# A change to a kernel

A Trainium2 kernel in raw Bass. Each change is traced through the code before it is run; then its result is given, and at the end why.

## The inputs

From the reference program:

~~~python
D_MODEL = 1024
BATCH = 1
SEQ = 256
DEPTH = 1
D_MIX = D_MODEL
D_ATTN = D_MIX // 2
HEAD_DIM_ATTN = 64
N_HEADS_ATTN = D_ATTN // HEAD_DIM_ATTN
D_MLSTM = D_MIX - D_ATTN
HEAD_DIM_MLSTM = 128
N_HEADS_MLSTM = D_MLSTM // HEAD_DIM_MLSTM
IN_SPLITS = (D_ATTN, 2 * D_ATTN, 3 * D_ATTN, 3 * D_ATTN + D_MLSTM, 3 * D_ATTN + 2 * D_MLSTM,
             3 * D_ATTN + 3 * D_MLSTM, 3 * D_ATTN + 3 * D_MLSTM + N_HEADS_MLSTM)
D_IN = 3 * D_ATTN + 3 * D_MLSTM + 2 * N_HEADS_MLSTM
DILATED_BRANCHES = ((128, 1), (512, 4), (2048, 16))
MAX_WINDOW = 2048
Q_BLOCK = 128
CONV_K = 4
MLSTM_CHUNK = 64
N_EXPERTS = 32
TOP_K = 4
D_FF = D_MODEL
SWIGLU_LIMIT = 7.0
SWIGLU_ALPHA = 1.702
EXPERT_BLOCK = 128
EPS = 1e-6
kernel_name = 'hybrid_dilated_attn_mlstm_moe'
_drawn_inputs = setup_inputs
def setup_inputs(seed: int = 0) -> dict:
    key = jax.random.key(seed)
    ks = jax.random.split(key, 20)
    def nrm(k, shape, scale):
        return scale * jax.random.normal(k, shape, jnp.float32)
    L = DEPTH
    return {
        'x': nrm(ks[0], (BATCH, SEQ, D_MODEL), 1.0),
        'norm1_g': 1.0 + nrm(ks[1], (L, D_MODEL), 0.1),
        'w_in': nrm(ks[2], (L, D_MODEL, D_IN), D_MODEL ** -0.5),
        'q_norm_g': 1.0 + nrm(ks[3], (L, HEAD_DIM_ATTN), 0.1),
        'k_norm_g': 1.0 + nrm(ks[4], (L, HEAD_DIM_ATTN), 0.1),
        'conv_w': nrm(ks[5], (L, CONV_K, D_MLSTM), CONV_K ** -0.5),
        'conv_b': nrm(ks[6], (L, D_MLSTM), 0.02),
        'w_mq': nrm(ks[7], (L, N_HEADS_MLSTM, HEAD_DIM_MLSTM, HEAD_DIM_MLSTM), HEAD_DIM_MLSTM ** -0.5),
        'w_mk': nrm(ks[8], (L, N_HEADS_MLSTM, HEAD_DIM_MLSTM, HEAD_DIM_MLSTM), HEAD_DIM_MLSTM ** -0.5),
        'b_igate': nrm(ks[9], (L, N_HEADS_MLSTM), 0.1),
        'b_fgate': jnp.linspace(3.0, 6.0, N_HEADS_MLSTM)[None, :] + nrm(ks[10], (L, N_HEADS_MLSTM), 0.1),
        'mh_norm_g': 1.0 + nrm(ks[11], (L, N_HEADS_MLSTM, HEAD_DIM_MLSTM), 0.1),
        'w_out': nrm(ks[12], (L, D_MIX, D_MODEL), D_MIX ** -0.5),
        'norm2_g': 1.0 + nrm(ks[13], (L, D_MODEL), 0.1),
        'w_router': nrm(ks[14], (L, D_MODEL, N_EXPERTS), D_MODEL ** -0.5),
        'b_router': nrm(ks[15], (L, N_EXPERTS), 0.01),
        'w_gate_up': nrm(ks[16], (L, N_EXPERTS, D_MODEL, 2 * D_FF), D_MODEL ** -0.5),
        'b_gate_up': nrm(ks[17], (L, N_EXPERTS, 2 * D_FF), 0.02),
        'w_down': nrm(ks[18], (L, N_EXPERTS, D_FF, D_MODEL), D_FF ** -0.5),
        'b_down': nrm(ks[19], (L, N_EXPERTS, D_MODEL), 0.02),
    }
def setup_inputs(seed=0):
    import zlib
    import numpy as np
    out = dict(_drawn_inputs(seed))
    spreads = {}
    factors = {'b_igate': 64.0, 'b_gate_up': 5.54, 'b_down': 6.461}
    for name, (base, spread) in spreads.items():
        noise = np.random.default_rng([zlib.crc32(name.encode()), seed]).standard_normal(out[name].shape)
        drawn = base * np.exp(spread * noise) if base else spread * noise
        out[name] = __import__('jax').numpy.asarray(drawn.astype(out[name].dtype))
    for name, factor in factors.items():
        out[name] = (out[name] * factor).astype(out[name].dtype)
    return out
~~~

## The kernel

This version passes the check below. Parts that the changes do not touch are left out, as marked.

~~~python
from contextlib import ExitStack
import numpy as np
import concourse.bass as bass
from concourse import mybir
F32 = mybir.dt.float32
BF16 = mybir.dt.bfloat16
I32 = mybir.dt.int32
U32 = mybir.dt.uint32
ALU = mybir.AluOpType
ACT = mybir.ActivationFunctionType
AX = mybir.AxisListType
P = 128
SEQ = 256
D = 1024
T = SEQ // P
KD = D // P
HALF = D // 2
BANK = 512
HA, DA = 8, 64
HM, DM = 4, 128
TAPS = 4
NE, TOPK = 32, 4
FF = D
CAP = 64
ACC = (2, 3, 4, 5)
TURN = (0, 1, 6, 7)
RUN = 2
DRUN = 4
GUN = KD // RUN
DN = KD // DRUN
KINDS = GUN + DN
PIECES = 12
PIECE = RUN * 2 * FF
LAP = 2
LAPS = 14
LAST = NE - 1 - LAP * LAPS
LOADS_A_LAP = KINDS * LAP // PIECES
TINT = (1, 0)
PAIRS = HA // 2
ROUNDS = SEQ // CAP
LIMIT, ALPHA = 7.0, 1.702
EPS = 1e-6
MASKED = -1e30
TAKEN = 1000.0
SW = P + SEQ
WINS = 4
WARM = (5, 4)
RANK = (ACC[2], 6)
ROWS_AT = (7, ACC[3])
# ... lines 50 to 59 left out
def tint(n):
    return TINT[(n - 1) % LAP]
LOAD_ORDER = [(n, k) for n in range(NE - 2) for k in range(KINDS)] + [(n, k) for n in (NE - 2, NE - 1) for k in range(GUN)] \
    + [(n, GUN + c) for n in (NE - 2, NE - 1) for c in range(DN)]
TURN_OF = {nk: i for i, nk in enumerate(LOAD_ORDER)}
def piece_of(n, k):
    return TURN_OF[n, k] % PIECES
def loads_before(n, k):
    return TURN_OF[n, k] // PIECES
IN_HALVES = (piece_of(2, 0), piece_of(2, 1), piece_of(2, GUN))
PIECE_LOADS = [len(range(s, KINDS * NE, PIECES)) + (s in IN_HALVES) for s in range(PIECES)]
def layer_kernel(nc, x, norm1_g, w_in, q_norm_g, k_norm_g, conv_w, conv_b, w_mq, w_mk, b_igate, b_fgate,
                 mh_norm_g, w_out, norm2_g, w_router, b_router, w_gate_up, b_gate_up, w_down, b_down,
                 attn_bias, out):
    with ExitStack() as ctx:
        def sb(name, shape, dt=F32):
            return ctx.enter_context(nc.sbuf_tensor(name, shape, dt))
        def sem(name):
            return ctx.enter_context(nc.semaphore(name))
        ring = sb("ring", [P, PIECES * PIECE])
        def gu_half(s):
            return ring[:, s * PIECE:(s + 1) * PIECE].rearrange("p (j n) -> p j n", j=RUN)
        def down_piece(s):
            return ring[:, s * PIECE:(s + 1) * PIECE].rearrange("p (k n) -> p k n", k=DRUN)
        win = ring[:, 0:4 * PIECE].rearrange("p (b k n) -> p b k n", b=WINS, k=KD)
        wout = [ring[:, s * PIECE:(s + 1) * PIECE].rearrange("p (k n) -> p k n", k=4) for s in (8, 10)]
# ... lines 86 to 92 left out
        PADW = SEQ + TAPS - 1
# ... lines 94 to 119 left out
        mix_flat = ring[:, 11 * PIECE + KD * SEQ:12 * PIECE]
        mix_t = mix_flat.rearrange("p (k n) -> p k n", k=KD)
        rows_i, rows_f, rows_l, rows_b, ones_r = (mix_flat[0:HM, i * SEQ:(i + 1) * SEQ] for i in range(5))
        late = sb("late", [P, 2 * BANK])
        om = late[:, :].rearrange("p (t n) -> p t n", t=T)
        bdn = late[:, 0:BANK]
        act_t = late[:, 0:BANK]
        y_sb = late[:, BANK:2 * BANK]
        xe_flat = sb("xe_t", [P, BANK])
        xe_t = xe_flat[:, :].rearrange("p (k n) -> p k n", k=KD)
        last_t = xe_flat[:, :]
        slot_i = xe_flat[:, 0:2 * CAP].bitcast(I32)
        expert_i = xe_flat[:, 2 * CAP:2 * CAP + NE].bitcast(I32)
        s_sb = sb("s_sb", [P, len(TINT), SEQ])
        gate_t = s_sb[:, 1, 0:P]
        bgu = sb("bgu", [P, BANK])
        row_of = sb("row_of", [P, CAP])
        pickg = sb("pickg", [P, T, 2 * CAP])
# ... lines 138 to 144 left out
        part_t = gate_buf[:, T * TOPK * NE:T * TOPK * NE + T * P].rearrange("p (t n) -> p t n", t=T)
        sig_buf = sb("sig_g", [P, BANK])
        sig_g = sig_buf[:, :]
        rows_a = sig_buf[0:HM, 0:SEQ]
        squares = sig_buf[:, :]
        if_parts = sig_buf[:, SEQ:2 * SEQ]
        up_buf = sb("up_c", [P, BANK])
# ... lines 152 to 155 left out
        qkg = sb("qkg", [P, 2])
        ident = sb("ident", [P, P])
        ones = sb("ones", [P, P])
        before = s_sb[:, 0, 0:P]
        slot = sb("slot", [P, 2 * CAP])
        expert_no = sb("expert_no", [P, NE])
        vec = sb("vec", [P, ROWS])
# ... lines 163 to 181 left out
        gate = sb("gate", [P, T, NE])
        pos = sb("pos", [P, T, NE])
# ... lines 184 to 186 left out
        bank = [ctx.enter_context(nc.psum_tensor(f"bank{i}", [P, BANK], F32)) for i in range(8)]
# ... lines 188 to 197 left out
        ld_bdn = sem("ld_bdn")
        ld_piece = [sem(f"ld_piece{s}") for s in range(PIECES)]
        ld_last = sem("ld_last")
        ld_bgu = sem("ld_bgu")
        pool_step = sem("pool_step")
        consts = sem("consts")
        dve_step = sem("dve_step")
# ... lines 205 to 217 left out
        z_xm = sem("z_xm")
        z_if = sem("z_if")
        z_v = sem("z_v")
        z_fill = sem("z_fill")
# ... lines 222 to 283 left out
        gates_ready = sem("gates_ready")
        ranks = sem("ranks")
        gate_turned = sem("gate_turned")
        bank6_read = sem("bank6_read")
        pmax_ready = sem("pmax_ready")
        pmax_turned = sem("pmax_turned")
        flag_ready = sem("flag_ready")
        pos_ready = sem("pos_ready")
        picked = sem("picked")
        picked_t0 = sem("picked_t0")
        gathered_q0 = sem("gathered_q0")
        xr_other = sem("xr_other")
        xe_early = sem("xe_early")
# ... lines 297 to 301 left out
        gu_used = sem("gu_used")
        gu_row_used = sem("gu_row_used")
        d_rows_used = sem("d_rows_used")
# ... lines 305 to 311 left out
        slots_turned = sem("slots_turned")
# ... lines 313 to 315 left out
        d_used = sem("d_used")
        y_spread = sem("y_spread")
# ... lines 318 to 321 left out
        BLOCKS = [0, HALF, 3 * HALF, 2 * HALF, 4 * HALF, 5 * HALF]
        def overflow(eng):
            eng.wait_ge(flag_ready, 1)
            return eng.value_load(flag[0:1, 0:1], min_val=0, max_val=1)
        block = ctx.enter_context(nc.Block())
        @block.sync
        def _(sp):
            def load_gu(e, h, s):
                sp.dma_start(gu_half(s), w_gate_up[0, e, h * RUN * P:(h + 1) * RUN * P, :].rearrange("(p j) n -> p j n", j=RUN))\
                    .then_inc(ld_piece[s], 16)
            def load_d(e, c, s, halves=False):
                rows = w_down[0, e, c * DRUN * P:(c + 1) * DRUN * P, :].rearrange("(p j) n -> p j n", j=DRUN)
                if halves:
                    sp.dma_start(down_piece(s)[:, 0:DRUN // 2, :], rows[:, 0:DRUN // 2, :]).then_inc(ld_piece[s], 16)
                    sp.dma_start(down_piece(s)[:, DRUN // 2:DRUN, :], rows[:, DRUN // 2:DRUN, :]).then_inc(ld_last, 16)
                else:
                    sp.dma_start(down_piece(s), rows).then_inc(ld_piece[s], 16)
            def load_win(b):
                sp.dma_start(win[:, b % WINS, :, :], w_in0[:, :, BLOCKS[b]:BLOCKS[b] + HALF]).then_inc(ld_win[b], 16)
# ... lines 341 to 370 left out
            for b in (4, 5):
                sp.wait_ge(z_q, 2 * (b - WINS) + 2)
                load_win(b)
            for b, used, n in ((2, z_xm, 2), (3, z_v, 2), (0, z_fill, 2)):
                sp.wait_ge(used, n)
                load_gu(0, b, b)
                if b == 2:
                    for i in range(4):
                        sp.dma_start(bgu[i * NE:(i + 1) * NE, :], b_gate_up[0, :, i * BANK:(i + 1) * BANK]).then_inc(ld_bgu, 16)
            sp.wait_ge(qkm, 4)
            load_d(0, 0, 4)
            sp.wait_ge(z_fill, 4)
            load_gu(0, 1, 1)
            sp.wait_ge(mix_a, 4)
# ... lines 385 to 392 left out
            sp.wait_ge(mix_m, HM)
            for g in range(2 * T):
                sp.dma_start(bdn[g * NE:(g + 1) * NE, :], b_down[0, :, (g % 2) * BANK:(g % 2 + 1) * BANK]).then_inc(ld_bdn, 16)
            sp.wait_ge(mixed, 4)
            load_d(1, 0, 10)
            sp.wait_ge(logit_parts, T)
            load_d(1, 1, 11)
            def free_of(base, n, k):
                at = TURN_OF[n, k] - PIECES
                m, was = LOAD_ORDER[at]
                if was >= GUN:
                    return d_used, DN * base + DN * m + was - GUN + 1
                return gu_used, GUN * base + GUN * m + was + 1
            def next_gu(base, far, n):
                for h in range(GUN):
                    used, count = free_of(base, n, h)
                    sp.wait_ge(used, count + (GUN if used is gu_used else DN) * far)
                    load_gu(far + n, h, piece_of(n, h))
            def next_d(base, far, n):
                for c in range(DN):
                    used, count = free_of(base, n, GUN + c)
                    sp.wait_ge(used, count + (GUN if used is gu_used else DN) * far)
                    load_d(far + n, c, piece_of(n, GUN + c), n == NE - 1 and c == DN - 1)
            def third(base, round_no):
                n = 2
                for h in range(2):
                    s = piece_of(n, h)
                    rows = w_gate_up[0, n, h * RUN * P:(h + 1) * RUN * P, :].rearrange("(p j) n -> p j n", j=RUN)
                    sp.wait_ge(gu_row_used, 2 * round_no + h + 1)
                    sp.dma_start(gu_half(s)[:, 0:1, :], rows[:, 0:1, :]).then_inc(ld_piece[s], 16)
                    sp.wait_ge(gu_used, GUN * base + h + 1)
                    sp.dma_start(gu_half(s)[:, 1:RUN, :], rows[:, 1:RUN, :]).then_inc(ld_piece[s], 16)
                for h in range(2, GUN):
                    sp.wait_ge(gu_used, GUN * base + h + 1)
                    load_gu(n, h, piece_of(n, h))
                s = piece_of(n, GUN)
                rows = w_down[0, n, 0:DRUN * P, :].rearrange("(p j) n -> p j n", j=DRUN)
                sp.wait_ge(d_rows_used, round_no + 1)
                sp.dma_start(down_piece(s)[:, 0:DRUN // 2, :], rows[:, 0:DRUN // 2, :]).then_inc(ld_piece[s], 16)
                sp.wait_ge(d_used, DN * base + 1)
                sp.dma_start(down_piece(s)[:, DRUN // 2:DRUN, :], rows[:, DRUN // 2:DRUN, :]).then_inc(ld_piece[s], 16)
                sp.wait_ge(d_used, DN * base + DN)
                load_d(n, 1, piece_of(n, GUN + 1))
            def weights(base, round_no):
                third(base, round_no)
                with sp.Fori(0, LAP * (LAPS - 1), LAP) as far:
                    for n in range(3, 3 + LAP):
                        next_gu(base, far, n)
                        next_d(base, far, n)
                for n in range(3 + LAP * (LAPS - 1), NE - 2):
                    next_gu(base, 0, n)
                    next_d(base, 0, n)
                next_gu(base, 0, NE - 2)
                next_gu(base, 0, NE - 1)
                next_d(base, 0, NE - 2)
                next_d(base, 0, NE - 1)
            weights(0, 0)
            more = overflow(sp)
            with sp.If(more > 0):
                with sp.Fori(1, ROUNDS) as r:
# ... lines 453 to 456 left out
                            load_gu(n, h, piece_of(n, h))
                        for c in range(DN):
                            load_d(n, c, piece_of(n, GUN + c))
                    weights(base, r)
            for t in range(T):
                for c in range(2):
                    sp.wait_ge(x_final, 2 * t + c + 1)
                    sp.dma_start(out[0, t * P:(t + 1) * P, c * BANK:(c + 1) * BANK],
                                 xres[:, t, c * BANK:(c + 1) * BANK]).then_inc(stored, 16)
            sp.wait_ge(stored, 16 * 2 * T)
        @block.gpsimd
# ... lines 468 to 498 left out
        def _(act_e):
# ... lines 500 to 650 left out
            def gathered_rows(n, dst):
                act.wait_ge(gathered, n + 1)
                act.activation(dst, bank[7][:, :], ACT.Copy).then_inc(xr_ready, 1)
            act.preload_act_table_set("sigmoid_and_others")
            act.wait_ge(gathered_q0, 1)
            act.activation(up_c[:, 0:SEQ], bank[ROWS_AT[0]][:, 0:SEQ], ACT.Copy).then_inc(xr_ready, 1)
            act.wait_ge(gate_turned, 1)
            act.activation(gate_t, bank[6][:, 0:P], ACT.Copy).then_inc(bank6_read, 1)
            def slots(n, u, src):
                act.wait_ge(slots_turned, n + 1)
                act.activation(s_sb[:, u, :], src[:, 0:SEQ], ACT.Copy).then_inc(slots_ready, 1)
            def sigmoid(n):
                act.wait_ge(gate_cut, n + 1)
                act.activation(sig_g, gate_c, ACT.Sigmoid, scale=ALPHA).then_inc(sig_ready, 1)
            def turned(n, dst, src):
                act.wait_ge(act_turned, n + 1)
                act.activation(dst, src[:, :], ACT.Copy).then_inc(act_t_ready, 1)
            def down(n, src=bank[6]):
                act.wait_ge(d_used, DN * n + DN)
                act.wait_ge(y_spread, n + 1)
                act.activation(y_sb, src[:, :], ACT.Copy).then_inc(bank6_read, 1)
            def expert(n, u):
                slots(n, u, bank[6])
                sigmoid(n)
                gathered_rows(n + 1, y_sb)
                turned(n, act_t, bank[6])
                down(n)
            def experts(base):
                expert(base, tint(0))
                with act.Fori(0, LAPS) as lap:
                    for j in range(1, 1 + LAP):
                        expert(base + LAP * lap + j, tint(j))
                for n in range(NE - LAST, NE - 2):
                    expert(base + n, tint(n))
                n = NE - 2
                slots(base + n, tint(n), bank[6])
                sigmoid(base + n)
                gathered_rows(base + n + 1, y_sb)
                turned(base + n, act_t, bank[6])
                sigmoid(base + n + 1)
                slots(base + n + 1, tint(n + 1), bank[7])
                turned(base + n + 1, last_t, bank[7])
                down(base + n)
                down(base + n + 1, bank[0])
            experts(0)
            more = overflow(act)
            with act.If(more > 0):
                with act.Fori(1, ROUNDS) as r:
# ... lines 699 to 701 left out
        def _(dve):
            steps = [0]
            def step(ins):
                steps[0] += 1
                ins.then_inc(dve_step, 1)
            def settle():
                dve.wait_ge(dve_step, steps[0])
# ... lines 709 to 896 left out
            def take_half(t, at):
                return dve.tensor_scalar(pick[:, t, :], slot[:, 0:CAP], at, rs2[:, t:t + 1], ALU.is_equal, ALU.mult)
            def take(e):
                for t in range(T):
                    ins = take_half(t, pos[:, t, bass.ds(e, 1)])
                ins.then_inc(picked, 1)
            for t in range(T):
                dve.wait_ge(ranks, t + 1)
                take_half(t, bank[RANK[t]][:, 0:1]).then_inc((picked_t0, picked)[t], 1)
            for t in range(T):
                dve.tensor_copy(pos[:, t, :], bank[RANK[t]][:, 0:NE]).then_inc(pos_ready, 1)
            dve.wait_ge(top_exp, T)
            step(dve.reciprocal(gsum[:, :], gsum[:, :]))
            settle()
# ... lines 911 to 945 left out
            def experts(base, flagged=None):
                dve.wait_ge(xr_turned, base + 1)
                if flagged:
                    gained(0, RUN).then_inc(xe_early, 1)
                    gained(RUN, 2 * RUN).then_inc(xe_ready, 1)
                    flagged()
                else:
                    gained().then_inc(xe_ready, 1)
                with dve.Fori(0, NE - 1) as e:
                    expert(e, base + e)
                expert(NE - 1, base + NE - 1, last=True)
            def any_left():
                dve.wait_ge(pos_ready, T)
                dve.tensor_reduce(pmax[:, :], pos[:, :, :], AX.XY, ALU.max).then_inc(pmax_ready, 1)
                dve.wait_ge(gates_ready, 1)
                dve.wait_ge(pmax_turned, 1)
# ... lines 962 to 966 left out
            with dve.If(more > 0):
                with dve.Fori(1, ROUNDS) as r:
                    base = r * NE
                    dve.wait_ge(pickg_ready, base)
                    dve.wait_ge(picked, base)
                    dve.tensor_scalar(pos[:, :, :], pos[:, :, :], -float(CAP), None, ALU.add).then_inc(moved, 1)
                    dve.wait_ge(moved, r)
                    dve.wait_ge(brow_used, base)
# ... lines 975 to 983 left out
        def _(pe):
# ... lines 985 to 1249 left out
            pe.matmul(bank[RANK[1]][:, 0:NE], before, mask[:, 1, :], start=False, stop=True).then_inc(ranks, 1)
            def tinted(base, lap, n):
                pe.wait_ge(gu_read, base + LAP * lap + n + 1)
                biased()
            def gather_first():
                for t in range(T):
                    pe.wait_ge((picked_t0, picked)[t], 1)
                    for q in range(2):
                        for c in range(2):
                            at = c * BANK + q * SEQ
                            mm = pe.matmul(bank[ROWS_AT[q]][c * CAP:(c + 1) * CAP, 0:SEQ], pick[:, t, :], xres[:, t, at:at + SEQ],
                                           start=(t == 0), stop=(t == T - 1), skip_group_check=True)
                        if t == T - 1:
                            mm.then_inc((gathered_q0, gathered)[q], 1)
            def gather(n):
                pe.wait_ge(picked, n + 1)
                for t in range(T):
                    for c in range(2):
                        mm = pe.matmul(bank[7][c * CAP:(c + 1) * CAP, :], pick[:, t, :], xres[:, t, c * BANK:(c + 1) * BANK],
                                       start=(t == 0), stop=(t == T - 1), skip_group_check=True)
                mm.then_inc(gathered, 1)
            def turn_rows(n, src, first=False):
                pe.wait_ge(xr_ready, n + 1)
                runs = src.rearrange("p (q m j) -> p q j m", q=2, j=RUN)
                for b in range(2 * RUN):
                    if first and b == RUN:
                        pe.wait_ge(xr_other, 1)
                    mm = pe.transpose(bank[7][:, b * P:(b + 1) * P], runs[:, b // RUN, b % RUN, :], ident[:, :])
                mm.then_inc(xr_turned, 1)
            def start_sum(t):
                if t == 0:
                    pe.wait_ge(ld_bdn, 16 * 2 * T)
                    pe.wait_ge(bank6_read, 1)
                    pe.wait_ge(x1_ready, 4)
                    pe.wait_ge(top_max, T)
                    pe.wait_ge(flag_ready, 1)
                for g in (2 * t, 2 * t + 1):
                    mm = pe.matmul(bank[ACC[g]][:, :], gate_t[g * NE:(g + 1) * NE, :],
                                   bdn[g * NE:(g + 1) * NE, :], start=True, stop=False, skip_group_check=True)
                if t == T - 1:
                    mm.then_inc(y_spread, 1)
            def spread(n, u, t, done=None):
                pe.wait_ge(bank6_read, n + 2)
                for c in range(2):
                    if done and c:
                        mm.then_inc(done, 1)
                    mm = pe.matmul(bank[ACC[2 * t + c]][:, :], s_sb[c * CAP:(c + 1) * CAP, u, t * P:(t + 1) * P],
                                   y_sb[c * CAP:(c + 1) * CAP, :], start=False, stop=False, skip_group_check=True)
                if done:
                    mm.then_inc(done, 1)
                elif t == T - 1:
                    mm.then_inc(y_spread, 1)
            def turn_gates():
                pe.wait_ge(gates_ready, 1)
                for g in range(2 * T):
                    mm = pe.matmul(bank[6][g * NE:(g + 1) * NE, 0:P], gate[:, g // 2, :], ident[:, :], start=True, stop=True,
                                   skip_group_check=True)
                mm.then_inc(gate_turned, 1)
                pe.wait_ge(pmax_ready, 1)
                pe.transpose(bank[ACC[3]][0:1, 0:P], pmax[:, :], ident[:, :]).then_inc(pmax_turned, 1)
            def gate_up(base, lap, n, round_no, first=False):
                now = base + LAP * lap + n
                if n:
                    tinted(base, lap, n)
                if first:
                    pe.wait_ge(xe_early, 1)
                else:
                    pe.wait_ge(xe_ready, now + 1)
                for k in range(KD):
                    if first and k == RUN:
                        pe.wait_ge(xe_ready, 1)
                    if first and k == 2 * RUN:
                        turn_gates()
                    s = piece_of(n, k // RUN)
                    w = gu_half(s)
                    if k % RUN == 0:
                        halves = int(n >= 2 and s in IN_HALVES)
                        pe.wait_ge(ld_piece[s], 16 * (PIECE_LOADS[s] * round_no + LOADS_A_LAP * lap + loads_before(n, k // RUN) + halves) + 16)
                    for h in range(2):
                        for c in range(2):
                            at = h * FF + c * BANK
                            mm = pe.matmul(bank[h][c * CAP:(c + 1) * CAP, :], xe_t[:, k, :], w[:, k % RUN, at:at + BANK],
                                           start=False, stop=(k == KD - 1), skip_group_check=True)
                    if n == 0 and k in (0, RUN):
                        mm.then_inc(gu_row_used, 1)
                    if k % RUN == RUN - 1:
                        mm.then_inc(gu_used, 1)
            def turn_slots(now, dst):
                pe.wait_ge(pickg_ready, now + 1)
                for t in range(T):
                    mm = pe.transpose(dst[:, t * P:(t + 1) * P], pickg[:, t, :], ident[:, :])
                mm.then_inc(slots_turned, 1)
            def turn_act(now, dst):
                pe.wait_ge(act_ready, now + 1)
                pe.wait_ge(slots_ready, now + 1)
                act_runs = up_c.rearrange("p (m j) -> p j m", j=DRUN)
                for j in range(DRUN):
                    mm = pe.transpose(dst[:, j * P:(j + 1) * P], act_runs[:, j, :], ident[:, :])
                mm.then_inc(act_turned, 1)
            def down(now, lap, n, round_no, turned, dst=bank[6], ks=range(KD)):
                pe.wait_ge(act_t_ready, now + 1)
                for k in ks:
                    s = piece_of(n, GUN + k // DRUN)
                    w = down_piece(s)
                    if k % DRUN == 0:
                        halves = int(n >= 2 and s in IN_HALVES)
                        pe.wait_ge(ld_piece[s], 16 * (PIECE_LOADS[s] * round_no + LOADS_A_LAP * lap + loads_before(n, GUN + k // DRUN) + halves) + 16)
                    if n == NE - 1 and k == KD - DRUN // 2:
                        pe.wait_ge(ld_last, 16 * round_no + 16)
                    at = (k % DRUN) * P + (k // DRUN) * CAP
                    for c in range(2):
                        mm = pe.matmul(dst[c * CAP:(c + 1) * CAP, :], turned[:, at:at + CAP], w[:, k % DRUN, c * BANK:(c + 1) * BANK],
                                       start=(k == 0), stop=(k == KD - 1), skip_group_check=True)
                    if n == 0 and k == DRUN // 2 - 1:
                        mm.then_inc(d_rows_used, 1)
                    if k % DRUN == DRUN - 1:
                        mm.then_inc(d_used, 1)
            def expert(base, lap, n, round_no, meanwhile=None):
                now = base + LAP * lap + n
                gate_up(base, lap, n, round_no, meanwhile is not None)
                pe.wait_ge(bank6_read, now + 1)
                turn_slots(now, bank[6])
                for t in range(T):
                    if meanwhile:
                        meanwhile(t)
                    else:
                        spread(now - 1, tint(n - 1 if n else NE - 1), t)
                gather(now + 1)
                turn_act(now, bank[6])
                turn_rows(now + 1, y_sb)
                down(now, lap, n, round_no, act_t)
            def last_two(base, round_no):
                n = NE - 2
                now = base + n
                gate_up(base, 0, n, round_no)
                pe.wait_ge(bank6_read, now + 1)
                turn_slots(now, bank[6])
                for t in range(T):
                    spread(now - 1, tint(n - 1), t)
                gather(now + 1)
                turn_act(now, bank[6])
                turn_rows(now + 1, y_sb)
                gate_up(base, 0, n + 1, round_no)
                turn_slots(now + 1, bank[7])
                down(now, 0, n, round_no, act_t, ks=range(DRUN))
                turn_act(now + 1, bank[7])
                down(now, 0, n, round_no, act_t, ks=range(DRUN, KD))
                down(now + 1, 0, n + 1, round_no, last_t, bank[0], range(DRUN))
                for t in range(T):
                    spread(now, tint(n), t)
                down(now + 1, 0, n + 1, round_no, last_t, bank[0], range(DRUN, KD))
            def experts(base, round_no, meanwhile=None):
                expert(base, 0, 0, round_no, meanwhile)
                with pe.Fori(0, LAPS) as lap:
                    for n in range(1, 1 + LAP):
                        expert(base, lap, n, round_no)
                for n in range(NE - LAST, NE - 2):
                    expert(base, 0, n, round_no)
                last_two(base, round_no)
            gather_first()
            turn_rows(0, up_c, first=True)
            experts(0, 0, start_sum)
            more = overflow(pe)
            with pe.If(more > 0):
                with pe.Fori(1, ROUNDS) as r:
                    pe.wait_ge(bank6_read, r * NE + 1)
                    gather(r * NE)
                    tinted(r * NE, 0, 0)
                    turn_rows(r * NE, up_c)
                    experts(r * NE, r)
                pe.wait_ge(bank6_read, ROUNDS * NE + 1)
            for t in range(T):
                spread(NE - 1, tint(NE - 1), t, acc_final)
_INS = ['x', 'norm1_g', 'w_in', 'q_norm_g', 'k_norm_g', 'conv_w', 'conv_b', 'w_mq', 'w_mk', 'b_igate', 'b_fgate',
        'mh_norm_g', 'w_out', 'norm2_g', 'w_router', 'b_router', 'w_gate_up', 'b_gate_up', 'w_down', 'b_down']
def kernel(**inputs):
# ... lines 1426 to 1430 left out
    for name, a in given:
        arrays[f"in_{name}"] = a
        args.append(nc.dram_tensor(f"in_{name}", a.shape, mybir.dt.from_np(a.dtype), kind="ExternalInput").ap())
    args.append(nc.dram_tensor("out", (1, SEQ, D), F32, kind="ExternalOutput").ap())
# ... lines 1435 to 1438 left out
~~~

## The check

Each version is built for the chip and then run in the instruction-level simulator with its race detector on. The run must end, and the outputs must be finite and agree with the reference within bounds. A version can fail by a data race, a semaphore race, a deadlock, NaN or inf, wrong values, a read of memory that it has not written, or a refusal by the build. The simulator fills memory that was never written with NaN and refuses most reads of bytes that still belong to an earlier tile.

## Change 1, to the kernel above

~~~diff
--- before.py
+++ after.py
@@ -33,7 +33,6 @@
 PIECE = RUN * 2 * FF
 LAP = 2
 LAPS = 14
-LAST = NE - 1 - LAP * LAPS
 LOADS_A_LAP = KINDS * LAP // PIECES
 TINT = (1, 0)
 PAIRS = HA // 2
@@ -66,8 +65,8 @@
     return TURN_OF[n, k] % PIECES
 def loads_before(n, k):
     return TURN_OF[n, k] // PIECES
-IN_HALVES = (piece_of(2, 0), piece_of(2, 1), piece_of(2, GUN))
-PIECE_LOADS = [len(range(s, KINDS * NE, PIECES)) + (s in IN_HALVES) for s in range(PIECES)]
+MORE_PARTS = {piece_of(2, 0): 1, piece_of(2, 1): 1, piece_of(2, GUN): 2, piece_of(2, GUN + 1): 1}
+PIECE_LOADS = [len(range(s, KINDS * NE, PIECES)) + MORE_PARTS.get(s, 0) for s in range(PIECES)]
 def layer_kernel(nc, x, norm1_g, w_in, q_norm_g, k_norm_g, conv_w, conv_b, w_mq, w_mk, b_igate, b_fgate,
                  mh_norm_g, w_out, norm2_g, w_router, b_router, w_gate_up, b_gate_up, w_down, b_down,
                  attn_bias, out):
@@ -79,6 +78,8 @@
         ring = sb("ring", [P, PIECES * PIECE])
         def gu_half(s):
             return ring[:, s * PIECE:(s + 1) * PIECE].rearrange("p (j n) -> p j n", j=RUN)
+        def gu_flat(s):
+            return ring[:, s * PIECE:(s + 1) * PIECE]
         def down_piece(s):
             return ring[:, s * PIECE:(s + 1) * PIECE].rearrange("p (k n) -> p k n", k=DRUN)
         win = ring[:, 0:4 * PIECE].rearrange("p (b k n) -> p b k n", b=WINS, k=KD)
@@ -120,8 +121,9 @@
         mix_flat = ring[:, 11 * PIECE + KD * SEQ:12 * PIECE]
         mix_t = mix_flat.rearrange("p (k n) -> p k n", k=KD)
         rows_i, rows_f, rows_l, rows_b, ones_r = (mix_flat[0:HM, i * SEQ:(i + 1) * SEQ] for i in range(5))
-        late = sb("late", [P, 2 * BANK])
-        om = late[:, :].rearrange("p (t n) -> p t n", t=T)
+        late = sb("late", [P, 3 * BANK])
+        om = late[:, 0:2 * BANK].rearrange("p (t n) -> p t n", t=T)
+        gate_row = late[:, BANK:3 * BANK]
         bdn = late[:, 0:BANK]
         act_t = late[:, 0:BANK]
         y_sb = late[:, BANK:2 * BANK]
@@ -131,7 +133,6 @@
         slot_i = xe_flat[:, 0:2 * CAP].bitcast(I32)
         expert_i = xe_flat[:, 2 * CAP:2 * CAP + NE].bitcast(I32)
         s_sb = sb("s_sb", [P, len(TINT), SEQ])
-        gate_t = s_sb[:, 1, 0:P]
         bgu = sb("bgu", [P, BANK])
         row_of = sb("row_of", [P, CAP])
         pickg = sb("pickg", [P, T, 2 * CAP])
@@ -145,6 +146,7 @@
         part_t = gate_buf[:, T * TOPK * NE:T * TOPK * NE + T * P].rearrange("p (t n) -> p t n", t=T)
         sig_buf = sb("sig_g", [P, BANK])
         sig_g = sig_buf[:, :]
+        act_t0 = sig_buf[:, :]
         rows_a = sig_buf[0:HM, 0:SEQ]
         squares = sig_buf[:, :]
         if_parts = sig_buf[:, SEQ:2 * SEQ]
@@ -156,6 +158,7 @@
         qkg = sb("qkg", [P, 2])
         ident = sb("ident", [P, P])
         ones = sb("ones", [P, P])
+        gate_t = ones[:, :]
         before = s_sb[:, 0, 0:P]
         slot = sb("slot", [P, 2 * CAP])
         expert_no = sb("expert_no", [P, NE])
@@ -198,6 +201,7 @@
         ld_bdn = sem("ld_bdn")
         ld_piece = [sem(f"ld_piece{s}") for s in range(PIECES)]
         ld_last = sem("ld_last")
+        ld_ahead = sem("ld_ahead")
         ld_bgu = sem("ld_bgu")
         pool_step = sem("pool_step")
         consts = sem("consts")
@@ -284,13 +288,12 @@
         gates_ready = sem("gates_ready")
         ranks = sem("ranks")
         gate_turned = sem("gate_turned")
+        gate_t_ready = sem("gate_t_ready")
         bank6_read = sem("bank6_read")
         pmax_ready = sem("pmax_ready")
         pmax_turned = sem("pmax_turned")
         flag_ready = sem("flag_ready")
-        pos_ready = sem("pos_ready")
         picked = sem("picked")
-        picked_t0 = sem("picked_t0")
         gathered_q0 = sem("gathered_q0")
         xr_other = sem("xr_other")
         xe_early = sem("xe_early")
@@ -371,12 +374,21 @@
             for b in (4, 5):
                 sp.wait_ge(z_q, 2 * (b - WINS) + 2)
                 load_win(b)
-            for b, used, n in ((2, z_xm, 2), (3, z_v, 2), (0, z_fill, 2)):
-                sp.wait_ge(used, n)
-                load_gu(0, b, b)
-                if b == 2:
-                    for i in range(4):
-                        sp.dma_start(bgu[i * NE:(i + 1) * NE, :], b_gate_up[0, :, i * BANK:(i + 1) * BANK]).then_inc(ld_bgu, 16)
+            def pair_rows(e, h):
+                return w_gate_up[0, e, h * RUN * P:(h + 1) * RUN * P, :].rearrange("(p j) n -> p (j n)", j=RUN)
+            def load_ahead():
+                sp.dma_start(gu_flat(GUN - 1)[:, 0:FF], pair_rows(2, GUN - 1)[:, 0:FF]).then_inc(ld_ahead, 16)
+            def load_rest(e):
+                sp.dma_start(gu_flat(GUN - 1)[:, FF:PIECE], pair_rows(e, GUN - 1)[:, FF:PIECE]).then_inc(ld_piece[GUN - 1], 16)
+            sp.wait_ge(z_xm, 2)
+            load_gu(0, 2, 2)
+            for i in range(4):
+                sp.dma_start(bgu[i * NE:(i + 1) * NE, :], b_gate_up[0, :, i * BANK:(i + 1) * BANK]).then_inc(ld_bgu, 16)
+            sp.wait_ge(z_v, 2)
+            load_rest(0)
+            load_ahead()
+            sp.wait_ge(z_fill, 2)
+            load_gu(0, 0, 0)
             sp.wait_ge(qkm, 4)
             load_d(0, 0, 4)
             sp.wait_ge(z_fill, 4)
@@ -393,6 +405,7 @@
             sp.wait_ge(mix_m, HM)
             for g in range(2 * T):
                 sp.dma_start(bdn[g * NE:(g + 1) * NE, :], b_down[0, :, (g % 2) * BANK:(g % 2 + 1) * BANK]).then_inc(ld_bdn, 16)
+            sp.dma_start(gate_row, pair_rows(0, GUN - 1)[:, 0:FF]).then_inc(ld_bdn, 16)
             sp.wait_ge(mixed, 4)
             load_d(1, 0, 10)
             sp.wait_ge(logit_parts, T)
@@ -413,7 +426,7 @@
                     used, count = free_of(base, n, GUN + c)
                     sp.wait_ge(used, count + (GUN if used is gu_used else DN) * far)
                     load_d(far + n, c, piece_of(n, GUN + c), n == NE - 1 and c == DN - 1)
-            def third(base, round_no):
+            def third(base, round_no, later):
                 n = 2
                 for h in range(2):
                     s = piece_of(n, h)
@@ -422,19 +435,25 @@
                     sp.dma_start(gu_half(s)[:, 0:1, :], rows[:, 0:1, :]).then_inc(ld_piece[s], 16)
                     sp.wait_ge(gu_used, GUN * base + h + 1)
                     sp.dma_start(gu_half(s)[:, 1:RUN, :], rows[:, 1:RUN, :]).then_inc(ld_piece[s], 16)
-                for h in range(2, GUN):
-                    sp.wait_ge(gu_used, GUN * base + h + 1)
-                    load_gu(n, h, piece_of(n, h))
-                s = piece_of(n, GUN)
-                rows = w_down[0, n, 0:DRUN * P, :].rearrange("(p j) n -> p j n", j=DRUN)
-                sp.wait_ge(d_rows_used, round_no + 1)
-                sp.dma_start(down_piece(s)[:, 0:DRUN // 2, :], rows[:, 0:DRUN // 2, :]).then_inc(ld_piece[s], 16)
-                sp.wait_ge(d_used, DN * base + 1)
-                sp.dma_start(down_piece(s)[:, DRUN // 2:DRUN, :], rows[:, DRUN // 2:DRUN, :]).then_inc(ld_piece[s], 16)
-                sp.wait_ge(d_used, DN * base + DN)
-                load_d(n, 1, piece_of(n, GUN + 1))
-            def weights(base, round_no):
-                third(base, round_no)
+                sp.wait_ge(gu_used, GUN * base + GUN - 1)
+                load_gu(n, GUN - 2, piece_of(n, GUN - 2))
+                sp.wait_ge(gu_used, GUN * base + GUN)
+                if later:
+                    load_ahead()
+                load_rest(n)
+                at = 0
+                for c, cuts in ((0, (0, 1, 2, DRUN)), (1, (0, 2, DRUN))):
+                    s = piece_of(n, GUN + c)
+                    rows = w_down[0, n, c * DRUN * P:(c + 1) * DRUN * P, :].rearrange("(p j) n -> p j n", j=DRUN)
+                    for lo, hi in zip(cuts, cuts[1:]):
+                        if hi < DRUN:
+                            at += 1
+                            sp.wait_ge(d_rows_used, 3 * round_no + at)
+                        else:
+                            sp.wait_ge(d_used, DN * base + c + 1)
+                        sp.dma_start(down_piece(s)[:, lo:hi, :], rows[:, lo:hi, :]).then_inc(ld_piece[s], 16)
+            def weights(base, round_no, later=False):
+                third(base, round_no, later)
                 with sp.Fori(0, LAP * (LAPS - 1), LAP) as far:
                     for n in range(3, 3 + LAP):
                         next_gu(base, far, n)
@@ -457,7 +476,7 @@
                             load_gu(n, h, piece_of(n, h))
                         for c in range(DN):
                             load_d(n, c, piece_of(n, GUN + c))
-                    weights(base, r)
+                    weights(base, r, True)
             for t in range(T):
                 for c in range(2):
                     sp.wait_ge(x_final, 2 * t + c + 1)
@@ -654,8 +673,6 @@
             act.preload_act_table_set("sigmoid_and_others")
             act.wait_ge(gathered_q0, 1)
             act.activation(up_c[:, 0:SEQ], bank[ROWS_AT[0]][:, 0:SEQ], ACT.Copy).then_inc(xr_ready, 1)
-            act.wait_ge(gate_turned, 1)
-            act.activation(gate_t, bank[6][:, 0:P], ACT.Copy).then_inc(bank6_read, 1)
             def slots(n, u, src):
                 act.wait_ge(slots_turned, n + 1)
                 act.activation(s_sb[:, u, :], src[:, 0:SEQ], ACT.Copy).then_inc(slots_ready, 1)
@@ -665,23 +682,28 @@
             def turned(n, dst, src):
                 act.wait_ge(act_turned, n + 1)
                 act.activation(dst, src[:, :], ACT.Copy).then_inc(act_t_ready, 1)
-            def down(n, src=bank[6]):
+            def down(n, src=bank[6], first=False):
                 act.wait_ge(d_used, DN * n + DN)
-                act.wait_ge(y_spread, n + 1)
+                if not first:
+                    act.wait_ge(y_spread, n)
                 act.activation(y_sb, src[:, :], ACT.Copy).then_inc(bank6_read, 1)
-            def expert(n, u):
+            def expert(n, u, dst=act_t, first=False):
                 slots(n, u, bank[6])
                 sigmoid(n)
                 gathered_rows(n + 1, y_sb)
-                turned(n, act_t, bank[6])
-                down(n)
-            def experts(base):
-                expert(base, tint(0))
+                turned(n, dst, bank[6])
+                down(n, first=first)
+            def gates_turned():
+                act.wait_ge(gate_turned, 1)
+                act.activation(gate_t, bank[6][:, SEQ:SEQ + P], ACT.Copy).then_inc(gate_t_ready, 1)
+            def experts(base, first=False):
+                expert(base, tint(0), act_t0, first)
+                if first:
+                    gates_turned()
+                expert(base + 1, tint(1))
                 with act.Fori(0, LAPS) as lap:
-                    for j in range(1, 1 + LAP):
+                    for j in range(2, 2 + LAP):
                         expert(base + LAP * lap + j, tint(j))
-                for n in range(NE - LAST, NE - 2):
-                    expert(base + n, tint(n))
                 n = NE - 2
                 slots(base + n, tint(n), bank[6])
                 sigmoid(base + n)
@@ -692,7 +714,7 @@
                 turned(base + n + 1, last_t, bank[7])
                 down(base + n)
                 down(base + n + 1, bank[0])
-            experts(0)
+            experts(0, True)
             more = overflow(act)
             with act.If(more > 0):
                 with act.Fori(1, ROUNDS) as r:
@@ -902,9 +924,9 @@
                 ins.then_inc(picked, 1)
             for t in range(T):
                 dve.wait_ge(ranks, t + 1)
-                take_half(t, bank[RANK[t]][:, 0:1]).then_inc((picked_t0, picked)[t], 1)
+                take_half(t, bank[RANK[t]][:, 0:1]).then_inc(picked, 1)
             for t in range(T):
-                dve.tensor_copy(pos[:, t, :], bank[RANK[t]][:, 0:NE]).then_inc(pos_ready, 1)
+                step(dve.tensor_copy(pos[:, t, :], bank[RANK[t]][:, 0:NE]))
             dve.wait_ge(top_exp, T)
             step(dve.reciprocal(gsum[:, :], gsum[:, :]))
             settle()
@@ -955,7 +977,7 @@
                     expert(e, base + e)
                 expert(NE - 1, base + NE - 1, last=True)
             def any_left():
-                dve.wait_ge(pos_ready, T)
+                settle()
                 dve.tensor_reduce(pmax[:, :], pos[:, :, :], AX.XY, ALU.max).then_inc(pmax_ready, 1)
                 dve.wait_ge(gates_ready, 1)
                 dve.wait_ge(pmax_turned, 1)
@@ -968,7 +990,7 @@
                 with dve.Fori(1, ROUNDS) as r:
                     base = r * NE
                     dve.wait_ge(pickg_ready, base)
-                    dve.wait_ge(picked, base)
+                    dve.wait_ge(picked, base + 1)
                     dve.tensor_scalar(pos[:, :, :], pos[:, :, :], -float(CAP), None, ALU.add).then_inc(moved, 1)
                     dve.wait_ge(moved, r)
                     dve.wait_ge(brow_used, base)
@@ -1253,7 +1275,7 @@
                 biased()
             def gather_first():
                 for t in range(T):
-                    pe.wait_ge((picked_t0, picked)[t], 1)
+                    pe.wait_ge(picked, t + 1)
                     for q in range(2):
                         for c in range(2):
                             at = c * BANK + q * SEQ
@@ -1262,7 +1284,7 @@
                         if t == T - 1:
                             mm.then_inc((gathered_q0, gathered)[q], 1)
             def gather(n):
-                pe.wait_ge(picked, n + 1)
+                pe.wait_ge(picked, n + 2)
                 for t in range(T):
                     for c in range(2):
                         mm = pe.matmul(bank[7][c * CAP:(c + 1) * CAP, :], pick[:, t, :], xres[:, t, c * BANK:(c + 1) * BANK],
@@ -1278,18 +1300,15 @@
                 mm.then_inc(xr_turned, 1)
             def start_sum(t):
                 if t == 0:
-                    pe.wait_ge(ld_bdn, 16 * 2 * T)
-                    pe.wait_ge(bank6_read, 1)
+                    pe.wait_ge(ld_bdn, 16 * (2 * T + 1))
                     pe.wait_ge(x1_ready, 4)
                     pe.wait_ge(top_max, T)
                     pe.wait_ge(flag_ready, 1)
                 for g in (2 * t, 2 * t + 1):
-                    mm = pe.matmul(bank[ACC[g]][:, :], gate_t[g * NE:(g + 1) * NE, :],
-                                   bdn[g * NE:(g + 1) * NE, :], start=True, stop=False, skip_group_check=True)
-                if t == T - 1:
-                    mm.then_inc(y_spread, 1)
+                    pe.matmul(bank[ACC[g]][:, :], gate_t[g * NE:(g + 1) * NE, :],
+                              bdn[g * NE:(g + 1) * NE, :], start=True, stop=False, skip_group_check=True)
             def spread(n, u, t, done=None):
-                pe.wait_ge(bank6_read, n + 2)
+                pe.wait_ge(bank6_read, n + 1)
                 for c in range(2):
                     if done and c:
                         mm.then_inc(done, 1)
@@ -1302,12 +1321,13 @@
             def turn_gates():
                 pe.wait_ge(gates_ready, 1)
                 for g in range(2 * T):
-                    mm = pe.matmul(bank[6][g * NE:(g + 1) * NE, 0:P], gate[:, g // 2, :], ident[:, :], start=True, stop=True,
+                    mm = pe.matmul(bank[6][g * NE:(g + 1) * NE, SEQ:SEQ + P], gate[:, g // 2, :], ident[:, :], start=True, stop=True,
                                    skip_group_check=True)
                 mm.then_inc(gate_turned, 1)
+            def turn_pmax():
                 pe.wait_ge(pmax_ready, 1)
                 pe.transpose(bank[ACC[3]][0:1, 0:P], pmax[:, :], ident[:, :]).then_inc(pmax_turned, 1)
-            def gate_up(base, lap, n, round_no, first=False):
+            def gate_up(base, lap, n, round_no, first=False, with_gates=False):
                 now = base + LAP * lap + n
                 if n:
                     tinted(base, lap, n)
@@ -1319,16 +1339,25 @@
                     if first and k == RUN:
                         pe.wait_ge(xe_ready, 1)
                     if first and k == 2 * RUN:
+                        turn_pmax()
+                    if with_gates and k == KD - RUN:
+                        pe.wait_ge(bank6_read, 1)
                         turn_gates()
                     s = piece_of(n, k // RUN)
                     w = gu_half(s)
                     if k % RUN == 0:
-                        halves = int(n >= 2 and s in IN_HALVES)
-                        pe.wait_ge(ld_piece[s], 16 * (PIECE_LOADS[s] * round_no + LOADS_A_LAP * lap + loads_before(n, k // RUN) + halves) + 16)
+                        parts = MORE_PARTS.get(s, 0) if n >= 2 else 0
+                        pe.wait_ge(ld_piece[s], 16 * (PIECE_LOADS[s] * round_no + LOADS_A_LAP * lap + loads_before(n, k // RUN) + parts) + 16)
+                    apart = first and k == KD - RUN
+                    if apart:
+                        pe.wait_ge(ld_bdn, 16 * (2 * T + 1))
+                    if n == 2 and k == KD - RUN:
+                        pe.wait_ge(ld_ahead, 16 * round_no + 16)
                     for h in range(2):
                         for c in range(2):
                             at = h * FF + c * BANK
-                            mm = pe.matmul(bank[h][c * CAP:(c + 1) * CAP, :], xe_t[:, k, :], w[:, k % RUN, at:at + BANK],
+                            rows = gate_row[:, at:at + BANK] if apart and h == 0 else w[:, k % RUN, at:at + BANK]
+                            mm = pe.matmul(bank[h][c * CAP:(c + 1) * CAP, :], xe_t[:, k, :], rows,
                                            start=False, stop=(k == KD - 1), skip_group_check=True)
                     if n == 0 and k in (0, RUN):
                         mm.then_inc(gu_row_used, 1)
@@ -1352,37 +1381,53 @@
                     s = piece_of(n, GUN + k // DRUN)
                     w = down_piece(s)
                     if k % DRUN == 0:
-                        halves = int(n >= 2 and s in IN_HALVES)
-                        pe.wait_ge(ld_piece[s], 16 * (PIECE_LOADS[s] * round_no + LOADS_A_LAP * lap + loads_before(n, GUN + k // DRUN) + halves) + 16)
+                        parts = MORE_PARTS.get(s, 0) if n >= 2 else 0
+                        pe.wait_ge(ld_piece[s], 16 * (PIECE_LOADS[s] * round_no + LOADS_A_LAP * lap + loads_before(n, GUN + k // DRUN) + parts) + 16)
                     if n == NE - 1 and k == KD - DRUN // 2:
                         pe.wait_ge(ld_last, 16 * round_no + 16)
                     at = (k % DRUN) * P + (k // DRUN) * CAP
                     for c in range(2):
                         mm = pe.matmul(dst[c * CAP:(c + 1) * CAP, :], turned[:, at:at + CAP], w[:, k % DRUN, c * BANK:(c + 1) * BANK],
                                        start=(k == 0), stop=(k == KD - 1), skip_group_check=True)
-                    if n == 0 and k == DRUN // 2 - 1:
+                    if n == 0 and k in (0, 1, DRUN + 1):
                         mm.then_inc(d_rows_used, 1)
                     if k % DRUN == DRUN - 1:
                         mm.then_inc(d_used, 1)
-            def expert(base, lap, n, round_no, meanwhile=None):
+            def expert(base, lap, n, round_no):
                 now = base + LAP * lap + n
-                gate_up(base, lap, n, round_no, meanwhile is not None)
-                pe.wait_ge(bank6_read, now + 1)
+                gate_up(base, lap, n, round_no)
+                pe.wait_ge(bank6_read, now)
                 turn_slots(now, bank[6])
                 for t in range(T):
-                    if meanwhile:
-                        meanwhile(t)
-                    else:
-                        spread(now - 1, tint(n - 1 if n else NE - 1), t)
+                    spread(now - 1, tint(n - 1 if n else NE - 1), t)
                 gather(now + 1)
                 turn_act(now, bank[6])
                 turn_rows(now + 1, y_sb)
-                down(now, lap, n, round_no, act_t)
+                down(now, lap, n, round_no, act_t if n else act_t0)
+            def first_expert():
+                gate_up(0, 0, 0, 0, True)
+                turn_slots(0, bank[6])
+                gather(1)
+                turn_act(0, bank[6])
+                turn_rows(1, y_sb)
+                down(0, 0, 0, 0, act_t0)
+            def second_expert():
+                gate_up(0, 0, 1, 0, with_gates=True)
+                pe.wait_ge(gate_t_ready, 1)
+                turn_slots(1, bank[6])
+                for t in range(T):
+                    start_sum(t)
+                for t in range(T):
+                    spread(0, tint(0), t)
+                gather(2)
+                turn_act(1, bank[6])
+                turn_rows(2, y_sb)
+                down(1, 0, 1, 0, act_t)
             def last_two(base, round_no):
                 n = NE - 2
                 now = base + n
                 gate_up(base, 0, n, round_no)
-                pe.wait_ge(bank6_read, now + 1)
+                pe.wait_ge(bank6_read, now)
                 turn_slots(now, bank[6])
                 for t in range(T):
                     spread(now - 1, tint(n - 1), t)
@@ -1398,26 +1443,29 @@
                 for t in range(T):
                     spread(now, tint(n), t)
                 down(now + 1, 0, n + 1, round_no, last_t, bank[0], range(DRUN, KD))
-            def experts(base, round_no, meanwhile=None):
-                expert(base, 0, 0, round_no, meanwhile)
+            def experts(base, round_no, first=False):
+                if first:
+                    first_expert()
+                    second_expert()
+                else:
+                    expert(base, 0, 0, round_no)
+                    expert(base, 0, 1, round_no)
                 with pe.Fori(0, LAPS) as lap:
-                    for n in range(1, 1 + LAP):
+                    for n in range(2, 2 + LAP):
                         expert(base, lap, n, round_no)
-                for n in range(NE - LAST, NE - 2):
-                    expert(base, 0, n, round_no)
                 last_two(base, round_no)
             gather_first()
             turn_rows(0, up_c, first=True)
-            experts(0, 0, start_sum)
+            experts(0, 0, True)
             more = overflow(pe)
             with pe.If(more > 0):
                 with pe.Fori(1, ROUNDS) as r:
-                    pe.wait_ge(bank6_read, r * NE + 1)
+                    pe.wait_ge(bank6_read, r * NE)
                     gather(r * NE)
                     tinted(r * NE, 0, 0)
                     turn_rows(r * NE, up_c)
                     experts(r * NE, r)
-                pe.wait_ge(bank6_read, ROUNDS * NE + 1)
+                pe.wait_ge(bank6_read, ROUNDS * NE)
             for t in range(T):
                 spread(NE - 1, tint(NE - 1), t, acc_final)
 _INS = ['x', 'norm1_g', 'w_in', 'q_norm_g', 'k_norm_g', 'conv_w', 'conv_b', 'w_mq', 'w_mk', 'b_igate', 'b_fgate',
~~~

### Trace

1. Hunks, in order.
 - Constants: `LAST` goes. `IN_HALVES` becomes `MORE_PARTS`, which feeds `PIECE_LOADS`.
 - Buffers: `gu_flat` is a flat view of a ring piece. `late` grows to 3*BANK, with `gate_row` on its columns 512:1536. `gate_t` moves from `s_sb[:, 1]` to `ones`. `act_t0` is `sig_buf`.
 - Semaphores: `ld_ahead` and `gate_t_ready` in, `pos_ready` and `picked_t0` out.
 - SP: piece 3 is loaded as `load_rest(0)` plus `load_ahead()`, `gate_row` is loaded on `ld_bdn`, and `third` is recut.
 - ACT: the gate copy moves after expert 0, `down` shifts its `y_spread` wait, and the loop starts at expert 2.
 - DVE: `picked` gets both first increments, and `pos` copies go through `step`.
 - PE: `bank6_read` waits drop by one, `turn_pmax` is split off, experts 0 and 1 get their own code, and the loop takes n = 2, 3.

2. Piece counts. GUN = 4, DN = 2, KINDS = 6, so expert 2 has pieces 0 to 5 and `MORE_PARTS` is {0:1, 1:1, 4:2, 5:1}. For piece 4 the cuts (0,1,2,4) make three DMAs; expert 0 made one, total 64. Expert 2 waits 16*(1+2)+16 = 64. Piece 5 gets 1+2 loads = 48, and its wait is 16*(1+1)+16 = 48. Piece 3 gets one `ld_piece` load per use, plus `ld_ahead`. Last trip of the loop, lap 13, n = 3: expert 29, pieces 6 to 11, no parts, 14+1 earlier loads. For n = 31 the gate/up pieces are 4 to 7; pieces 4 and 5 still add their parts. Each wait is for the full total, which heeds the Trainium skill's DMA page: a partial sum over DMAs sharing a semaphore says nothing about which landed.

3. Does `load_ahead` overwrite rows that expert 0 still needs? It writes columns 0:1024 of piece 3, the gate half of row j = 0 (k = 6). Expert 0 takes that part from `gate_row[:, at:at + BANK] if apart and h == 0`, with at = 0 or 512. Its other reads at k = 6 and 7 lie in 1024:4096, written by `load_rest(0)`. Expert 2 waits `ld_ahead` >= 16 at k = 6. In later laps that wait is already met, and piece 3 has then been loaded whole by `load_gu`. In round r, `later` repeats the load after `gu_used` reaches GUN*base+GUN, and expert 0 there has `first` false and reads the full piece. The two regions are disjoint and the DRAM merge of (j n) is contiguous.

4. `gate_row` shares `late` with `om`'s second half and `y_sb`. Its load follows `sp.wait_ge(mix_m, HM)`, as the `bdn` load does. The lines that read `om` and raise `mix_m` are left out, so whether HM counts cover both row tiles cannot be read off. The first `y_sb` write, `gathered_rows(1, y_sb)`, waits `gathered` >= 2, which PE raises after all of `gate_up(0)`; that read had itself waited `ld_bdn` >= 80 = 16*5. No overwrite there. Columns 1024:1536 have no other printed user.

5. Recut `third`. PE raises `d_rows_used` at k = 0, 1, 5, three a round. SP waits 3r+1 for row 0, 3r+2 for row 1, `d_used` 2*base+1 for rows 2:4; then 3r+3 for rows 0:2 of piece 5 and `d_used` 2*base+2 for the rest. Each increment sits on the c = 1 matmul, and the TensorE page has matmuls finish in program order. Closed.

6. Bank 6 at expert 0. The wait before `turn_slots(0, bank[6])` is removed, while DVE read rank 1 from bank 6. `turn_pmax()` runs at k = 4 of `gate_up(0)` and waits `pmax_ready`; DVE's `any_left` issues that after `settle()`, which now covers the stepped `pos` copies from bank 6, and the earlier `take_half` read precedes them on the same in-order queue. So those reads are done. `any_left` runs before DVE's `Fori`, so the Python step total is right there.

7. `turn_gates` at expert 1. It waits `bank6_read` >= 1 (ACT's `down(0)`), writes bank 6 columns 256:384, and raises `gate_turned`. ACT, after `down(0)`, copies to `gate_t` and raises `gate_t_ready`; PE waits it before `turn_slots(1)`. Is there a cycle? ACT's `down(0)` needs `d_used` >= 2, raised by PE's `down(0)` before `gate_up(1)`, and no longer needs `y_spread`. DVE's flag needs `pmax_turned`, given in expert 0. No cycle, and no ACT read beside a PE write in bank 6.

8. `gate_t` on `ones`. Earlier PE matmuls reading `ones` precede `gate_turned` on PE. A later reader would see gates. `biased`, `keep_warm` and part of `any_left` are left out; the printed lines after this point name `ones` nowhere.

9. `act_t0` on `sig_buf`. `turned(0, act_t0, ...)` waits `act_turned`, which follows `act_ready`, by which DVE has made the product (its lines in `expert` are left out). PE's `down(0)` reads it; `sigmoid(1)` comes on ACT after `down(0)` waited `d_used` >= 2. `bdn` keeps `late[:, 0:512]` until `start_sum`, which PE runs before `turn_act(1)`, so ACT's write of `act_t` comes later. PE uses `act_t if n else act_t0`, matching ACT in every round.

10. Shifted counts. `bank6_read` is n+1 after `down(n)`: `expert(now)` waits now, `spread(n)` waits n+1, rounds wait r*NE, the end ROUNDS*NE. `y_spread` is n+1 after `spread(n)`: `down(1)` waits 1, `down(15)` waits 15, `down(31)` waits 31, met by `spread(30)`, which precedes the final half of `down(31)`. `picked` is 2 after the first takes; `gather(n)` waits n+2 and DVE base+1, both shifted by one. All its increments come from DVE in order, so none can stand in for another.

11. Loops. ACT and PE run experts 0, 1, then 2+2*lap and 3+2*lap up to 29, then 30 and 31. `tint` gives 0, 1, 0, 1, with 29 -> 1 and 31 -> 1; `slots(31)` follows `spread(29)` on PE.

12. `start_sum` opens banks 2 to 5 with start=True just before `spread(0)` accumulates. Bank 5's pmax read ends before `flag_ready`, which it waits on. `spread(0)` then adds to set bits.

13. Space. Growth is 2 KiB per partition; several tensors are in omitted lines, so no total can be formed. The semaphore count is unchanged, two in and two out.

14. No printed line yields a fault. The riskiest access is the early write of expert 2's gate columns into piece 3, issued before expert 0 has used that piece; `gate_row[:, at:at + BANK] if apart and h == 0` closes it, with the `ld_bdn` and `ld_ahead` waits. What remains are omitted readers of `om` and `ones`, and space. The forecast is a pass.

Verdict before the run: it passes the check (chance of passing: 82 in 100).

### Result

The version passed the check. It also gave the right result on a Trainium2 chip.

## Why change 1 passed

A near version failed with a data race:

~~~text
PsumBankConflict: PSUM bank conflict (core 0): Activation READ(bank6) and the earlier PE WRITE(bank6) both use PSUM bank 6, partitions 0-31, and nothing orders them: the earlier instruction is PE instruction #457 and engine Activation is only synchronized with PE instructions through #455.
Prior Instruction I-2150 :  PE Matmult out=[dt.float32@bank6_set+128:[[512, 128], [1, 128]]] in=[dt.float32@ident_set:[[128, 128], [1, 128]], dt.float32@pickg_set+128:[[256, 128], [1, 128]]] start_tensor_calc=True stop_tensor_calc=True is_transpose=True tile_size=(128, 128) tile_position=(0, 0)  update:S[slots_turned]++1
[cut]
~~~

From that version to this one:

~~~diff
--- before.py
+++ after.py
@@ -1302,5 +1302,4 @@
                 if t == 0:
                     pe.wait_ge(ld_bdn, 16 * (2 * T + 1))
-                    pe.wait_ge(gate_t_ready, 1)
                     pe.wait_ge(x1_ready, 4)
                     pe.wait_ge(top_max, T)
@@ -1329,5 +1328,5 @@
                 pe.wait_ge(pmax_ready, 1)
                 pe.transpose(bank[ACC[3]][0:1, 0:P], pmax[:, :], ident[:, :]).then_inc(pmax_turned, 1)
-            def gate_up(base, lap, n, round_no, first=False):
+            def gate_up(base, lap, n, round_no, first=False, with_gates=False):
                 now = base + LAP * lap + n
                 if n:
@@ -1342,4 +1341,7 @@
                     if first and k == 2 * RUN:
                         turn_pmax()
+                    if with_gates and k == KD - RUN:
+                        pe.wait_ge(bank6_read, 1)
+                        turn_gates()
                     s = piece_of(n, k // RUN)
                     w = gu_half(s)
@@ -1411,13 +1413,12 @@
                 down(0, 0, 0, 0, act_t0)
             def second_expert():
-                gate_up(0, 0, 1, 0)
-                pe.wait_ge(bank6_read, 1)
-                turn_gates()
+                gate_up(0, 0, 1, 0, with_gates=True)
+                pe.wait_ge(gate_t_ready, 1)
                 turn_slots(1, bank[6])
+                for t in range(T):
+                    start_sum(t)
+                for t in range(T):
+                    spread(0, tint(0), t)
                 gather(2)
-                for t in range(T):
-                    start_sum(t)
-                for t in range(T):
-                    spread(0, tint(0), t)
                 turn_act(1, bank[6])
                 turn_rows(2, y_sb)
~~~

Bank 6 at expert 1 is where it could most easily have broken. `turn_gates()` puts the gates in columns 256:384, ACT copies them to `gate_t`, and `turn_slots(1, bank[6])` then writes columns 0:256 of the same bank. Disjoint columns do not help: the PSUM page of the Trainium skill says two engines on one bank and 32-partition quadrant at the same time collide whatever the address.

The line that keeps it right is `pe.wait_ge(gate_t_ready, 1)`, now directly before `turn_slots(1, bank[6])`. ACT raises that semaphore with the copy itself, so the read has ended before PE writes.

The near version ran `turn_slots(1, bank[6])` straight after `turn_gates()` and held this wait only inside `start_sum`, after `gather(2)`. Its message names PE #457, the transpose into `bank6_set+128`, which raises `slots_turned`. ACT was synchronised only through #455, likely the last gate matmul, which raises `gate_turned`. The ACT read is cut off, but is likely the gate copy: `slots` would have waited on #457.

On the other side, `pe.wait_ge(bank6_read, 1)` before `turn_gates()` holds the gate matmuls behind ACT's `down(0)` read. In the kernel before the change, PE waited on `bank6_read`, raised by the gate copy, before `turn_slots`.

The trace in hindsight. The forecast was right. Step 7 decided it, with "PE waits it before `turn_slots(1)`". One count is false: step 2 gives expert 29 "14+1 earlier loads". Its pieces have turns 174 to 179, and each divided by 12 gives 14 earlier loads; the fifteenth is its own, and the wait is 16*14+16 = 240. The conclusion stands.

Step 4 on `om`, step 8 on later readers of `ones`, step 9 on the making of the product and step 13 on space rested on left-out lines. The result settles these for the check's run, and the chip gave the right result too. Since `more` is data-dependent, the printed text does not show whether the overflow rounds ran.

To carry over. When a PSUM evacuation moves to another place in the schedule, check that the writing engine waits for that read before its next write anywhere in the same bank and quadrant, not merely before the copied data is used.
